# A change to a kernel

A Trainium2 kernel in raw Bass. Each change is traced through the code before it is run; then its result is given, and at the end why.

## The inputs

From the reference program:

~~~python
D_MODEL = 1024
BATCH = 1
SEQ = 2048
DEPTH = 2
N_MIXERS = 2
N_ATTN_LAYERS = (DEPTH + 1) // 2
N_REC_LAYERS = DEPTH // 2
HEAD_DIM = 64
N_HEADS = D_MODEL // HEAD_DIM
N_KV_HEADS = 2
GROUP = N_HEADS // N_KV_HEADS
ATTN_WIDTH = N_HEADS * HEAD_DIM
KV_WIDTH = N_KV_HEADS * HEAD_DIM
ATTN_IN = 2 * ATTN_WIDTH + 2 * KV_WIDTH
WINDOW = 128
ATTN_BLOCK = 128
ROPE_THETA = 500000.0
ROPE_DIM = HEAD_DIM // 4
REC_HEADS = 8
REC_KEY_DIM = 128
REC_VALUE_DIM = D_MODEL // REC_HEADS
FORGET_DIM = REC_HEADS * REC_KEY_DIM
REC_WIDTH = REC_HEADS * REC_VALUE_DIM
REC_IN = 2 * FORGET_DIM + 2 * REC_WIDTH
REC_CHUNK = 32
NORM_EPS = 1e-6
DEPTH_2 = 1
D_MIX = D_MODEL
GLA_HEADS = 4
GLA_DK = 64
GLA_DV = 128
GLA_KW = GLA_HEADS * GLA_DK
GLA_VW = GLA_HEADS * GLA_DV
GLA_GATE_RANK = 16
GLA_TAU = 16.0
GLA_CHUNK = 64
RWKV_HEAD = 64
RWKV_W = D_MIX - GLA_VW
RWKV_HEADS = RWKV_W // RWKV_HEAD
RWKV_DECAY_RANK = 64
RWKV_A_RANK = 64
RWKV_GN_EPS = 64e-5
GLA_IN = sum(GLA_SPLITS)
def setup_inputs(seed=0):
    out = dict(first_inputs(seed))
    for name, value in second_inputs(seed + 1).items():
        if name != "x":
            out[name + "_2"] = value
    return out
def setup_inputs(seed=0):
    import zlib
    import numpy as np
    out = dict(_drawn_inputs(seed))
    spreads = {}
    factors = {'attn_sinks': 5.612,
     'rec_gnorm_w': 3.957,
     'gla_gate_bias_2': 4.971,
     'gla_norm_w_2': 4.459,
     'rwkv_w_up_2': 4.257,
     'rwkv_a0_2': 6.77,
     'rwkv_k_k_2': 4.081,
     'rwkv_k_a_2': 3.382,
     'rwkv_ln_w_2': 4.76,
     'rwkv_ln_b_2': 22.312}
    for name, (base, spread) in spreads.items():
        noise = np.random.default_rng([zlib.crc32(name.encode()), seed]).standard_normal(out[name].shape)
        drawn = base * np.exp(spread * noise) if base else spread * noise
        out[name] = __import__('jax').numpy.asarray(drawn.astype(out[name].dtype))
    for name, factor in factors.items():
        out[name] = (out[name] * factor).astype(out[name].dtype)
    return out
~~~

## The kernel

This version passes the check below. Parts that the changes do not touch are left out, as marked.

~~~python
import itertools
from contextlib import ExitStack
import numpy as np
import concourse.bass as bass
from concourse import mybir
F32 = mybir.dt.float32
F32R = mybir.dt.float32r
I32 = mybir.dt.int32
I8 = mybir.dt.int8
ACT = mybir.ActivationFunctionType
ALU = mybir.AluOpType
AX = mybir.AxisListType
P = 128
# ... lines 14 to 17 left out
G = 512
# ... lines 19 to 50 left out
for _name, (_, _, _n) in VECTORS.items():
# ... lines 52 to 58 left out
def constant_tables():
# ... lines 60 to 72 left out
    phases = {
        "common": {"ident": (s == t), "head_ones": (s // HD == t // HD), "ones": np.ones((P, P))},
# ... lines 75 to 96 left out
def bc(ap, axis, n):
# ... lines 98 to 100 left out
    return a.broadcast_to(shape)
# ... lines 102 to 104 left out
    def did(self, name):
        assert self.names[(self.n - self.base) % len(self.names)] == name, (name, self.names)
        self.n += 1
        return self.sem, self.each
    def by(self, name, unit=0):
        assert unit >= 0, (name, unit)
        return self.sem, self.each * (self.base + unit * len(self.names) + self.names.index(name) + 1)
# ... lines 112 to 120 left out
        before = self.order[i - len(self.aps)] if i >= len(self.aps) else None
# ... lines 122 to 132 left out
    for _ in gen:
# ... lines 134 to 142 left out
def act(e, out, a, f, bias=0.0, scale=1.0, accum=None):
    if accum is None:
        return e.activation(out, a, f, bias=bias, scale=scale)
    return e.activation(out, a, f, bias=bias, scale=scale, accum_out=accum)
# ... lines 147 to 150 left out
class Core:
# ... lines 152 to 155 left out
        self.before, self.freed, self.ready, self.moved, self.last_store, self.banks_free, self.head = [], [], [], [], None, [], None
# ... lines 157 to 170 left out
        self.arena = sb("arena", self.arena_words)
# ... lines 172 to 176 left out
    def c(self, name, phase="common"):
        o, w = self.at[phase][name]
        return self.tables[phase][:, o:o + w]
# ... lines 180 to 190 left out
    def room_cut(self, words):
        at = self.used
        return self.room(words), self.arena_cut[:, at:at + words]
    def rooms(self, n, words):
        return [self.room(words) for _ in range(n)]
    def steps(self, name, *names, each=1):
        if name not in self.known:
            self.known[name] = Steps(self.ctx.enter_context(self.nc.semaphore(name)), names, each)
        s = self.known[name]
        s.names, s.base = names, s.n
        if s not in self.every:
            self.every.append(s)
        return s
# ... lines 204 to 206 left out
        self.before = [s.end() for s in self.every if s.n and s not in kept]
# ... lines 208 to 214 left out
    def ln(self, out, a, bias=0.0, scale=1.0):
        if self.table != "ln":
            self.act.preload_act_table_set("natural_log_exp_and_others")
            self.table = "ln"
# ... lines 219 to 229 left out
def norm_steps(k):
    s = {"act": k.steps("norm_squares", "sq"), "dve": k.steps("norm_scale", "mean", "scaled"),
# ... lines 232 to 236 left out
    b, before = banks.take(f"h{half}", tile)
# ... lines 238 to 249 left out
def attention(k):
# ... lines 251 to 262 left out
    w_at = [k.room_cut(2 * 2 * WB) for _ in range(WN)]
# ... lines 264 to 284 left out
    prob, probT = k.rooms(2, QUAD * 2 * P), k.rooms(2, QUAD * 2 * P)
    stat = k.rooms(3, 6 * QUAD)
    th, ub = k.rooms(2, G), k.rooms(2, G)
# ... lines 288 to 392 left out
    def on_sp():
# ... lines 394 to 403 left out
        row = lambda out, src: sp.dma_start(out, src.unsqueeze(0).broadcast_to([P, src.shape[0]]))
# ... lines 405 to 517 left out
    def on_act():
        def rounded(n):
            if n < NG * PAIRS:
                a.wait_ge(*w_got[n % WN].by("in", n // WN))
                act(a, w_hi[n % WN], raw[n % WN], ACT.Copy).then_inc(*w_a.did("hi"))
        def na(t):
# ... lines 524 to 526 left out
            act(a, h_at(t), x_at(t), ACT.Square, accum=st[:, 4 * (t % 4):4 * (t % 4) + 1]).then_inc(*N["act"].did("sq"))
        def cut(g, c):
# ... lines 529 to 532 left out
            act(a, h_hi[g][:, c, :], k.hT[:, c, cols(g)], ACT.Copy).then_inc(*h_a.did("hi"))
# ... lines 534 to 561 left out
        def prep(t):
            for half in range(2):
# ... lines 564 to 566 left out
                act(a, qT[:, half * 512:(half + 1) * 512], banks.at(f"q{half}", t), ACT.Copy).then_inc(*Qa.did(f"q{half}"))
            kv = banks.at("k", t)[:, 0:2 * P].rearrange("p (g t) -> p g t", g=2)
            a.wait_ge(*Qpe.by("k", t))
            act(a, k_pair[t % 2][:, :, 1, :], kv, ACT.Copy)
            act(a, k_pair[(t + 1) % 2][:, :, 0, :], kv, ACT.Copy).then_inc(*Qa.did("k"))
        def scores(u):
            mx, ng, rs, se, dn, rc = stats(u)
            lo = view(u)[3]
            a.wait_ge(*s_v.by("ng", u))
            for h in range(QUAD):
                e = act(a, prob4(u)[:, h, lo:], prob4(u)[:, h, lo:], ACT.Exp, bias=ng[:, h:h + 1], accum=rs[:, h:h + 1])
# ... lines 578 to 580 left out
        def turn(u):
            for s in range(0 if u >= 4 else 1, 2):
# ... lines 583 to 588 left out
                act(a, probT4(u)[:, s], banks.at(f"t{s}", u).rearrange("p (h q) -> p h q", h=QUAD),
                    ACT.Copy).then_inc(*(t1_a if s else t0_a).did("t"))
        in_turn(na=na, lead=lead, cut=cut, fill=fill, angles=angles, prep=prep, scores=scores, turn=turn)
    def on_pool():
# ... lines 593 to 596 left out
        def rest(n):
            if n < NG * PAIRS:
                pool.wait_ge(*w_a.by("hi", n))
                for c in range(2):
                    ins = pool.tensor_tensor(w_lo[n % WN][:, c, :], raw[n % WN][:, c, :], w_hi[n % WN][:, c, :], ALU.subtract)
# ... lines 602 to 611 left out
    def on_dve():
# ... lines 613 to 644 left out
        def na(t):
            s0 = 4 * (t % 4)
            v.wait_ge(*N["act"].by("sq", t))
# ... lines 648 to 653 left out
        def cut(g, c):
            v.wait_ge(*h_a.by("hi", KC * g + c))
            v.tensor_tensor(k.hT_cut[:, c, cols(g)], k.hT[:, c, cols(g)], h_hi[g][:, c, :], ALU.subtract).then_inc(*h_v.did("lo"))
# ... lines 657 to 694 left out
        def rope(t):
# ... lines 696 to 703 left out
            cq, sq = bc(bc(csv[:, t, :], 1, 8), 1, 2), bc(bc(snv[:, t, :], 1, 8), 1, 2)
            v.wait_ge(*r_v.by("b", of_rows * (t // 4) + of_rows - 1))
            for i in range(2):
                v.tensor_tensor(qa[i], q2[i], cq, ALU.mult)
                v.tensor_tensor(qa[2 + i], q2[i], sq, ALU.mult)
# ... lines 709 to 712 left out
            v.tensor_tensor(k2[0], ka[0], ka[3], ALU.subtract)
            v.tensor_tensor(k2[1], ka[1], ka[2], ALU.add)
            v.tensor_tensor(q2[0], qa[0], qa[3], ALU.subtract)
# ... lines 716 to 721 left out
        def divide(u):
            mx, ng, rs, se, dn, rc = stats(u)
            lo = view(u)[3]
            v.wait_ge(*s_a.by("sink", u))
            v.tensor_tensor(dn, rs, se, ALU.add).then_inc(*d_v.did("sum"))
# ... lines 727 to 748 left out
        def scores(u):
            mx, ng, rs, se, dn, rc = stats(u)
# ... lines 751 to 767 left out
            v.tensor_tensor(se, sinks[:, h0:h0 + QUAD], mx, ALU.subtract).then_inc(*s_v.did("se"))
# ... lines 769 to 783 left out
def finish_layer(k, x_in, x_out, w_out, bias, post_w, next_w, last_w, h_out=None, head=None):
# ... lines 785 to 788 left out
    pairs, pairs_cut = (x.rearrange("p (c s n) -> p c s n", c=KC, s=2) for x in k.room_cut(2 * KC * D))
# ... lines 790 to 793 left out
    x_at, y_at, junk, st = k.rooms(2, D), k.rooms(2, D), k.room(D), k.room(16)
# ... lines 795 to 839 left out
    def on_sp():
# ... lines 841 to 869 left out
        for name, at, src in rows:
            sp.dma_start(at, src.unsqueeze(0).broadcast_to([P, D])).then_inc(*r_got.did("in"))
# ... lines 872 to 903 left out
    def on_act():
        def cut(t):
            act(a, part(k.hT_cut, t), part(k.oT, t), ACT.Copy).then_inc(*c_a.did("hi"))
        def rest(t):
            s0, y, x = 8 * (t % 2), y_at[t % 2], x_at[t % 2]
            if y_a is not None:
                for n in range(2):
# ... lines 911 to 913 left out
                    act(a, y[:, n * 512:(n + 1) * 512], banks.at(f"m{n}", t), ACT.Copy).then_inc(*y_a.did(f"y{n}"))
# ... lines 915 to 921 left out
        def rounded(c):
            a.wait_ge(*w_got[c].by("in"))
            act(a, wo_hi[:, c, :], wo[:, c, :], ACT.Copy).then_inc(*w_a.did("hi"))
# ... lines 925 to 936 left out
    def on_pool():
        def cut(t):
            pool.wait_ge(*c_a.by("hi", t))
            pool.tensor_tensor(part(k.oT_cut, t), part(k.oT, t), part(k.hT_cut, t), ALU.subtract).then_inc(*c_p.did("lo"))
# ... lines 941 to 952 left out
    def on_dve():
        def mean(t, which):
            s0 = 8 * (t % 2) + 4 * which
            v.wait_ge(*s_a.by(f"sq{which}", t))
# ... lines 957 to 988 left out
        v.tensor_tensor(part(k.oT_cut, 0), part(k.oT, 0), part(k.hT_cut, 0), ALU.subtract).then_inc(*c_v.did("lo"))
        for n, c in enumerate(early + later):
# ... lines 991 to 993 left out
            v.tensor_tensor(wo_lo[:, c, :], wo[:, c, :], wo_hi[:, c, :], ALU.subtract).then_inc(*w_v.did("lo"))
# ... lines 995 to 1011 left out
class RecurrenceHead:
# ... lines 1013 to 1016 left out
        self.rounded = {i: k.steps(f"wr{i}_rounded", "hi") for i, _ in self.order}
        self.rest = {i: k.steps(f"wr{i}_rest", "lo") for i, _ in self.order}
# ... lines 1019 to 1023 left out
        self.lo = {i: column(k.oT_cut, 2 * n) for n, (i, _) in enumerate(self.order)}
        self.hi = {i: column(k.oT_cut, 2 * n + 1) for n, (i, _) in enumerate(self.order)}
# ... lines 1026 to 1032 left out
    def on_act(self, t):
        a = self.k.act
        if t in (7, 8):
            i = self.order[t - 7][0]
            a.wait_ge(*self.got[i].by("in"))
            act(a, self.hi[i], self.raw[i], ACT.Copy).then_inc(*self.rounded[i].did("hi"))
        if t == 12:
            a.wait_ge(*self.rows_of(3))
            a.wait_ge(*self.products_of(11))
        if t in (12, 13):
            for c in range(4 * (t - 12), 4 * (t - 11)):
                act(a, self.h_hi[:, c, :], self.h[:, c, :], ACT.Copy).then_inc(*self.h_a.did("hi"))
    def on_pool(self, t):
        pool = self.k.pool
        if 8 <= t < 12:
            i = self.order[(t - 8) // 2][0]
            if t % 2 == 0:
                pool.wait_ge(*self.rounded[i].by("hi"))
            for quarter in (2 * (t % 2), 2 * (t % 2) + 1):
                c = slice(2 * quarter, 2 * quarter + 2)
                ins = pool.tensor_tensor(self.lo[i][:, c, :], self.raw[i][:, c, :], self.hi[i][:, c, :], ALU.subtract)
            if t % 2:
                ins.then_inc(*self.rest[i].did("lo"))
    def on_dve(self, t):
        v = self.k.dve
        for c in {12: (0, 1), 13: (2, 3, 4), 14: (5, 6, 7)}.get(t, ()):
            v.wait_ge(*self.h_a.by("hi", c))
            v.tensor_tensor(self.h_lo[:, c, :], self.h[:, c, :], self.h_hi[:, c, :], ALU.subtract).then_inc(*self.h_v.did("lo"))
    def on_pe(self, t, last_use):
        pe = self.k.pe
        if t < NT - 1:
            return
        for n, (i, name) in enumerate(self.order):
            pe.wait_ge(*last_use(n))
            pe.wait_ge(*self.rest[i].by("lo"))
            for c in range(KC):
                if n == 0:
                    pe.wait_ge(*self.h_v.by("lo", c))
                ins = product(pe, self.k.bank[n], (self.hi[i][:, c, :], self.lo[i][:, c, :]),
                              (self.h_hi[:, c, :], self.h_lo[:, c, :]), start=(c == 0), stop=(c == KC - 1))
            ins.then_inc(*self.products.did(name))
def recurrence(k):
    freed, head, banks_free = k.freed, k.head, k.banks_free
    early = [i for i, _ in head.order]
    k.phase(head.kept)
    nc, pe, a, v, pool, sp = k.nc, k.pe, k.act, k.dve, k.pool, k.sp
    w_in = k.ins["rec_w_in"][0]
    heads = D // RK
    w_at = [k.room_cut(2 * KC * RK) for _ in range(4)]
    raw = [x[0].rearrange("p (s c n) -> p s c n", s=2, c=KC)[:, 0] for x in w_at]
# ... lines 1083 to 1089 stand in the diff
    k.tables["recurrence"] = k.room(w)
    width = LEVELS * G // 2
    sel, sel_at = k.room(width // 4).bitcast(I8), k.oT[:, 0:4, G:G + width // 4]
    kept = k.room(heads * RK)
    lb = k.room(8 * KC)
    l0, l1, lm, bb, ab, nb = (lb[:, i * KC:(i + 1) * KC] for i in range(6))
    gn = k.room(1)
    fb, kb = Banks(k.bank[0:4]), Banks(k.bank[4:8])
    visits = [(half, h) for half in range(2) for h in range(heads)]
    UN = 2 * len(visits)
    unit = lambda u: (visits[u // 2][1], 2 * visits[u // 2][0] + u % 2)
    hi_of = lambda g: (k.oT_cut if g < NG // 2 else k.hT_cut)[:, :, ((g + NG // 2) % NG) * G:((g + NG // 2) % NG + 1) * G]
    cols = lambda g: slice(g * G, (g + 1) * G)
    view = lambda ap, H: ap.rearrange("p (n a i) -> p n a i", a=2, i=H)
    v4 = lambda ap: split_of(ap, 4)
    own = lambda make, at: [at[i] if i in at else make(i) for i in range(4)]
    w_got = own(lambda i: k.loads(f"wr{i}_loaded"), head.got)
    t_got, sel_got = k.loads("table_loaded"), k.loads("select_loaded")
    w_a = own(lambda i: k.steps(f"wr{i}_rounded", "hi"), head.rounded)
# ... lines 1109 to 1115 stand in the diff
    Fa = k.steps("front_scalar", "thf", "lg", "thq", "dx", "thz", "v")
# ... lines 1117 to 1125 stand in the diff
        s, name = at[kind]
        return s.by(name, u)
    def taken_back(kind, u):
        at = {"diag": (Bv, "diag"), "vt": (Ba, "vt"), "kt": (Bv, "kt"), "ds": (Bv, "st3"), "o": (Bv, "on"), "norm": (Ba, "ln")}
        s, name = at[kind] if kind in at else (Bv, kind)
        return s.by(name, u)
    def in_turn(front, back):
        run(front(0))
        for u in range(UN):
            merge((front(u + 1) if u + 1 < UN else None, 33), (back(u), 28))
    pieces = ((1, "f"), (0, "q"), (3, "z"), (2, "v"))
    name_of = dict(pieces)
    def turns(u):
        return unit(u + 1)[1] if u + 1 < UN and unit(u + 1)[0] == 0 else None
# ... lines 1140 to 1145 stand in the diff
                sp.wait_ge(*Fpe.by(name_of[i], 2 * visit - 1))
            h = visits[visit][1]
            sp.dma_start(raw[i], k.columns_of(w_in, i * D + h * RK, RK)).then_inc(*w_got[i].did("in"))
        for done in freed:
            sp.wait_ge(*done)
        for i, _ in pieces:
            if i not in early:
                load(i, 0)
        k.before.append(k.last_store())
        k.settle(sp)
        sp.dma_start(k.tables["recurrence"], k.ins["table"][:, o:o + w]).then_inc(*t_got.did("in"))
        sp.dma_start(sel_at, k.ins["select"].rearrange("p (a n) -> p a n", a=4)).then_inc(*sel_got.did("in"))
        for visit in range(1, len(visits)):
            for i, _ in pieces:
                load(i, visit)
    def on_pe():
        def project(i, name, u):
            h, g = unit(u)
            hi, lo = (head.hi[i], head.lo[i]) if u < 2 and i in early else (w_hi[i], w_lo[i])
            b, before = fb.take(name, u)
            if u % 2 == 0:
                pe.wait_ge(*w_p[i].by("lo", u // 2))
            if before is not None:
                pe.wait_ge(*taken_front(*before))
            for c in range(KC):
                if h == 0 and i == 1:
                    pe.wait_ge(*h_v.by("lo", g * KC + c))
                ins = product(pe, b, (hi[:, c, :], lo[:, c, :]), (hi_of(g)[:, c, :], k.hT_cut[:, c, cols(g)]),
                              start=(c == 0), stop=(c == KC - 1))
                if c == KC - 1:
                    ins.then_inc(*Fpe.did(name))
                yield
        def front(u):
            for i, name in pieces:
                if u or i not in early:
                    yield from project(i, name, u)
            if u == 0:
                pe.wait_ge(*banks_free[1])
        def back(u):
            h, g = unit(u)
            q, kk, vv = q_at[u % 2], k_at[u % 2], v_at[u % 2]
            yield
            b, before = kb.take("diag", u)
# ... lines 1189 to 1194 left out
            ins.then_inc(*Bpe.did("diag"))
            yield
            b, before = kb.take("vt", u)
# ... lines 1198 to 1203 left out
            ins.then_inc(*Bpe.did("vt"))
            yield
            for l in range(LEVELS):
# ... lines 1207 to 1210 left out
                e = e0_at if l == 0 else e_of(u, l - 1)
# ... lines 1212 to 1219 left out
                S = P if H == CH else LOW
                for i in range(G // W):
                    first, t0 = i * W % P, i * W
                    ins = pe.matmul(b[first:first + S, t0 // 2:(t0 + W) // 2], e[:, t0:t0 + S], view(e[:, t0:t0 + W], H)[:, :, 1, :],
                                    start=True, stop=True)
                ins.then_inc(*Bpe.did(f"l{l}"))
                if l in (2, 5):
                    for _ in range(3):
                        yield
            yield
            b, before = kb.take("kt", u)
            pe.wait_ge(*Bv.by("dk", u))
            if before is not None:
                pe.wait_ge(*taken_back(*before))
            for j in range(4):
                sl = slice(j * P, (j + 1) * P)
                ins = pe.transpose(b[:, sl], d_of(u, 6)[:, sl], k.c("ident"))
            ins.then_inc(*Bpe.did("kt"))
            for _ in range(4):
                yield
            b, before = kb.take("ds", u)
            pe.wait_ge(*Bv.by("kt", u))
            pe.wait_ge(*Ba.by("vt", u))
            if before is not None:
                pe.wait_ge(*taken_back(*before))
            for j in range(4):
                sl = slice(j * P, (j + 1) * P)
                ins = pe.matmul(b[:, sl], kt_at[:, sl], vv[:, sl], start=True, stop=True)
            ins.then_inc(*Bpe.did("ds"))
            for _ in range(3):
                yield
            b, before = kb.take("o", u)
            pe.wait_ge(*Bv.by("s6", u))
            if before is not None:
                pe.wait_ge(*taken_back(*before))
            for j in range(4):
                sl = slice(j * P, (j + 1) * P)
                old = old_state(u, j)
                ins = pe.matmul(b[:, sl], vv[:, sl], sc_at[:, sl], start=True, stop=old is None)
                if old is not None:
                    if j:
                        pe.wait_ge(*Bv.by(f"st{j - 1}", u))
                    ins = pe.matmul(b[:, sl], old, qt_at[:, sl], start=False, stop=True)
# ... lines 1263 to 1276 stand in the diff
    places = {}
    def place_states():
        i = 0
        for u in range(UN):
            h, g = unit(u)
            for j in range(4):
                if j == 3 and g == NG // 2 - 1:
                    places[u, j] = kept[:, h * RK:(h + 1) * RK]
                else:
                    places[u, j] = state[i % 5]
                    i += 1
    def old_state(u, j):
        h, g = unit(u)
        if j:
            return places[u, j - 1]
        if g == 0:
            return None
        return kept[:, h * RK:(h + 1) * RK] if g == NG // 2 else places[u - 1, 3]
    def on_act():
        def split(i, visit):
            a.wait_ge(*w_got[i].by("in", visit))
            act(a, w_hi[i], raw[i], ACT.Copy).then_inc(*w_a[i].did("hi"))
        def round_h(g, c, after=None):
            if after is not None:
                a.wait_ge(*Fpe.by("v", after))
            act(a, hi_of(g)[:, c, :], k.hT[:, c, cols(g)], ACT.Copy).then_inc(*h_a.did("hi"))
        def front(u):
            h, g = unit(u)
            visit = u // 2
            for t in range(33):
                if t == 1 and u % 2 == 0 and u:
                    split(3, visit)
                if t == 8:
                    a.wait_ge(*Fpe.by("f", u))
                    if u:
                        a.wait_ge(*Fv.by("b", u - 1))
                    else:
                        a.wait_ge(*set_v.by("ab"))
                    k.tanh(tf_at, fb.at("f", u), scale=0.5).then_inc(*Fa.did("thf"))
                    a.wait_ge(*Fa.by("thf", u))
                    k.ln(lg_at, tf_at, bias=ab[:, h:h + 1], scale=bb[:, h:h + 1]).then_inc(*Fa.did("lg"))
                if t == 16:
                    a.wait_ge(*Fpe.by("q", u))
# ... lines 1320 to 1324 left out
                if t == 17 and u % 2 and u + 1 < UN:
                    split(1, visit + 1)
                if t == 23:
                    a.wait_ge(*Fp.by("d", u))
                    act(a, e0_at, e0_at, ACT.Exp).then_inc(*Fa.did("dx"))
                if t == 24:
                    a.wait_ge(*Fpe.by("z", u))
                    if u:
                        a.wait_ge(*Bpe.by("vt", u - 1))
                    k.tanh(th(u, 1), fb.at("z", u), scale=0.5).then_inc(*Fa.did("thz"))
                if t == 25 and u % 2 and u + 1 < UN:
                    split(0, visit + 1)
                if 25 <= t and turns(u) is not None:
                    round_h(turns(u), t - 25, u - 1 if u else None)
                yield
            a.wait_ge(*Fv.by("q", u))
            a.wait_ge(*Fpe.by("v", u))
            act(a, th(u, 2), fb.at("v", u), ACT.Copy).then_inc(*Fa.did("v"))
        def level(u, l):
            a.wait_ge(*Bp.by(f"d{l}", u))
            act(a, d_of(u, l - 1), d_of(u, l - 1), ACT.Exp).then_inc(*Ba.did(f"dx{l}"))
        def back(u):
            h, g = unit(u)
            level(u, 1)
            yield
            yield
            yield
            for l in range(LEVELS):
                if l + 2 < LEVELS:
                    level(u, l + 2)
                    yield
                    if l == 0:
                        a.wait_ge(*Bpe.by("vt", u))
                        act(a, v_at[u % 2], kb.at("vt", u), ACT.Copy).then_inc(*Ba.did("vt"))
                elif l + 2 == LEVELS:
                    if u:
                        a.wait_ge(*Bv.by("st3", u - 1))
                    act(a, eb_at, b_at[u % 2], ACT.Exp).then_inc(*Ba.did("eb"))
                    a.wait_ge(*Bp.by("dk", u))
                    act(a, d_of(u, 6), d_of(u, 6), ACT.Exp).then_inc(*Ba.did("dk"))
                    yield
                yield
            for _ in range(9):
# ... lines 1368 to 1384 stand in the diff
        act(a, l1, l1, ACT.Exp).then_inc(*set_a.did("l1"))
        in_turn(front, back)
    def on_pool():
        def split(i, visit, quarter):
            c = slice(2 * quarter, 2 * quarter + 2)
            if quarter == 0:
                pool.wait_ge(*w_a[i].by("hi", visit))
            ins = pool.tensor_tensor(w_lo[i][:, c, :], raw[i][:, c, :], w_hi[i][:, c, :], ALU.subtract)
            if quarter == 3:
                ins.then_inc(*w_p[i].did("lo"))
        def differences(u, l, d):
            H = 1 << l
            b4, d4 = view(b_at[u % 2], H), view(d, H)
            ref = bc(b4[:, :, 0, H - 1], 2, H)
            pool.tensor_tensor(d4[:, :, 0, :], ref, b4[:, :, 0, :], ALU.subtract)
            return pool.tensor_tensor(d4[:, :, 1, :], b4[:, :, 1, :], ref, ALU.subtract)
        def front(u):
            visit = u // 2
            for t in range(33):
                if u % 2 == 0 and u:
                    if t in (2, 5, 8, 11):
                        split(3, visit, (t - 2) // 3)
                    if 18 <= t < 22:
                        split(2, visit, t - 18)
                if u % 2 and u + 1 < UN:
                    if 18 <= t < 22:
                        split(1, visit + 1, t - 18)
                    if 26 <= t < 30:
                        split(0, visit + 1, t - 26)
                if t == 22:
                    pool.wait_ge(*Fv.by("b", u))
                    if u:
                        pool.wait_ge(*Bpe.by("l0", u - 1))
                    differences(u, 0, e0_at).then_inc(*Fp.did("d"))
                yield
        def level(u, l):
            if l == 1 and u:
                pool.wait_ge(*Bv.by("e2_6", u - 1))
            if l == 2 and u:
                pool.wait_ge(*Bpe.by("kt", u - 1))
            if l == 3 and u:
                pool.wait_ge(*Bv.by("on", u - 1))
            if l >= 4:
                pool.wait_ge(*Bv.by(f"e2_{l - 3}", u))
            differences(u, l, d_of(u, l - 1)).then_inc(*Bp.did(f"d{l}"))
        def back(u):
# ... lines 1431 to 1434 left out
            for l in range(LEVELS):
# ... lines 1436 to 1438 left out
                elif l + 2 == LEVELS:
                    b = b_at[u % 2]
                    pool.wait_ge(*Bv.by("e2_4", u))
                    pool.tensor_tensor(v4(d_of(u, 6)), bc(v4(b)[:, :, P - 1], 2, P), v4(b), ALU.subtract).then_inc(*Bp.did("dk"))
# ... lines 1443 to 1446 left out
        for i, _ in pieces:
# ... lines 1448 to 1452 left out
    def on_dve():
        def rest_h(g, c):
            v.wait_ge(*h_a.by("hi", g * KC + c))
            v.tensor_tensor(k.hT_cut[:, c, cols(g)], k.hT[:, c, cols(g)], hi_of(g)[:, c, :],
                            ALU.subtract).then_inc(*h_v.did("lo"))
        def front(u):
            h, g = unit(u)
            q, kk, b, z = q_at[u % 2], k_at[u % 2], b_at[u % 2], z_at[u % 2]
            for t in range(33):
# ... lines 1462 to 1469 left out
                if t == 25:
                    v.wait_ge(*Fa.by("dx", u))
# ... lines 1472 to 1482 left out
            v.tensor_tensor(e4[:, :, 0, :], d4[:, :, 0, :], view(k_at[u % 2], H)[:, :, 0, :], ALU.mult).then_inc(*s.did(first))
            v.tensor_tensor(e4[:, :, 1, :], d4[:, :, 1, :], view(q_at[u % 2], H)[:, :, 1, :], ALU.mult).then_inc(*s.did(second))
        def level(u, l):
            v.wait_ge(*Ba.by(f"dx{l}", u))
            halves(u, l, e_of(u, l - 1), d_of(u, l - 1), Bv, f"e1_{l}", f"e2_{l}")
        def back(u):
            h, g = unit(u)
            q, kk, b, z = q_at[u % 2], k_at[u % 2], b_at[u % 2], z_at[u % 2]
            level(u, 1)
            yield
            v.wait_ge(*Bpe.by("diag", u))
            v.tensor_tensor(v4(sc_at), v4(kb.at("diag", u)), bc(k.c("ident"), 1, 4), ALU.mult).then_inc(*Bv.did("diag"))
            yield
            yield
            for l in range(LEVELS):
                H = 1 << l
                if l + 2 < LEVELS:
                    level(u, l + 2)
                    yield
                elif l + 2 == LEVELS:
                    d = d_of(u, 6)
                    v.wait_ge(*Ba.by("eb", u))
                    v.tensor_tensor(qt_at, q, eb_at, ALU.mult).then_inc(*Bv.did("qt"))
                    v.wait_ge(*Ba.by("dk", u))
                    v.tensor_tensor(d, d, kk, ALU.mult).then_inc(*Bv.did("dk"))
                    yield
                v.wait_ge(*Bpe.by(f"l{l}", u))
                v.wait_ge(*Bv.by(f"s{l - 1}" if l else "diag", u))
                v.copy_predicated(out=view(sc_at, H)[:, :, 1, :],
                                  mask=sel[:, l * G // 2:(l + 1) * G // 2].rearrange("p (n i) -> p n i", i=H),
                                  data=kb.at(f"s{l}", u)[:, 0:G // 2].rearrange("p (n i) -> p n i", i=H)).then_inc(*Bv.did(f"s{l}"))
                yield
            v.wait_ge(*Bpe.by("kt", u))
            v.tensor_copy(kt_at, kb.at("kt", u)).then_inc(*Bv.did("kt"))
            for _ in range(4):
                yield
            bs = kb.at("ds", u)
            v.wait_ge(*Bpe.by("ds", u))
            for j in range(4):
                sl, old, new = slice(j * P, (j + 1) * P), old_state(u, j), places[u, j]
                if j:
                    v.wait_ge(*Bv.by(f"st{j - 1}", u))
                if old is None:
# ... lines 1526 to 1532 stand in the diff
            v.wait_ge(*Bv.by("on", u))
            if u == 0:
                v.wait_ge(*Fpe.by("q", 1))
            stt(v, k.oT[:, h, cols(g)], e_of(u, 6), gn, z, ALU.mult, ALU.mult).then_inc(*Bv.did("out"))
            yield
        k.settle(v)
        v.wait_ge(*t_got.by("in"))
        v.wait_ge(*sel_got.by("in"))
        v.tensor_copy(sel.rearrange("p (a n) -> p a n", a=4), sel_at).then_inc(*set_v.did("sel"))
        v.tensor_copy(l0, k.cols("lb0")).then_inc(*set_v.did("lb0"))
        v.tensor_copy(l1, k.cols("lb1")).then_inc(*set_v.did("lb1"))
        v.tensor_copy(gn, k.cols("rec_gn")).then_inc(*set_v.did("gn"))
        v.wait_ge(*set_v.by("gn"))
        ts(v, gn, gn, 0.5, ALU.mult).then_inc(*set_v.did("half"))
        v.tensor_tensor(lm, l0, l1, ALU.max).then_inc(*set_v.did("max"))
        v.wait_ge(*set_v.by("max"))
        v.tensor_tensor(l0, l0, lm, ALU.subtract).then_inc(*set_v.did("x0"))
        v.tensor_tensor(l1, l1, lm, ALU.subtract).then_inc(*set_v.did("x1"))
        v.wait_ge(*set_a.by("l1"))
        v.tensor_tensor(lm, l0, l1, ALU.add).then_inc(*set_v.did("sum"))
        v.wait_ge(*set_v.by("sum"))
        v.reciprocal(lm, lm).then_inc(*set_v.did("rc"))
        v.wait_ge(*set_v.by("rc"))
        v.tensor_tensor(l1, l1, lm, ALU.mult).then_inc(*set_v.did("share"))
        v.wait_ge(*set_v.by("share"))
        ts(v, bb, l1, -0.5, ALU.mult, 0.5, ALU.add).then_inc(*set_v.did("bb"))
        v.wait_ge(*set_v.by("bb"))
        ts(v, nb, bb, -1.0, ALU.mult).then_inc(*set_v.did("nb"))
        ts(v, ab, l1, 1e-7, ALU.max).then_inc(*set_v.did("least"))
        v.wait_ge(*set_v.by("least"))
        v.tensor_tensor(ab, ab, bb, ALU.add).then_inc(*set_v.did("ab"))
        in_turn(front, back)
    place_states()
    on_sp()
    on_pe()
    on_act()
    on_pool()
    on_dve()
    k.freed = [(i, Fpe.by(name, UN - 1)) for i, name in pieces]
    k.ready = [Fpe.by("v", UN - 2), Bv.by("out", UN // 2 - 1)]
def gla(k):
    freed = k.freed
    k.phase()
    nc, pe, a, v, pool, sp = k.nc, k.pe, k.act, k.dve, k.pool, k.sp
    w_in = k.ins["w_in_2"][0]
    fb, kb = Banks(k.bank[0:3]), Banks(k.bank[3:8])
    wide = k.room_cut(4 * KC * P)
    w_at = [k.room_cut(2 * KC * P) for _ in range(3)]
# ... lines 1581 to 1592 left out
    q_at, eb_at, v_at = (k.rooms(2, n) for n in (G, G, 2 * G))
    ki_at, ks_at, kt_at, sc_at, s_at = k.room(G), k.room(G), k.room(G), k.rooms(2, G), k.room(8 * P)
    n_at, kept = k.rooms(2, G), k.rooms(2, P)
# ... lines 1596 to 1621 left out
    Fa = k.steps("gla_front_scalar", "abs", "ex", "lp", "eb", "en", "v0", "es", "v1", "th0", "th1")
    Fv = k.steps("gla_front_vector", "low", "gate", "b", "ki", "ks", "q", "z0", "z1")
    Fp = k.steps("gla_front_pool", "es")
    Bpe = k.steps("gla_back_products", "kt", "s", "d", "o", "n0", "n1")
    Ba = k.steps("gla_back_scalar", "kt", "sq0", "sq1", "ln0", "rs0", "ln1", "rs1")
    Bv = k.steps("gla_back_vector", "s0", "s1", "st0", *(f"st{i}" for i in range(1, 9)), "on0", "out0", "on1", "out1")
# ... lines 1628 to 1633 left out
    def taken_back(kind, u):
        at = {"kt": (Ba, "kt"), "s0": (Bv, "s0"), "s1": (Bv, "s1"), "d0": (Bv, "st8"), "d1": (Bv, "st8"),
              "o0": (Bv, "on0"), "o1": (Bv, "on1"), "n0": (Ba, "ln0"), "n1": (Ba, "ln1")}
# ... lines 1637 to 1686 left out
    def on_pe():
# ... lines 1688 to 1751 left out
        def back(u):
            g, p = units[u]
            yield
            b = back_bank("kt", u)
# ... lines 1756 to 1758 left out
            ins.then_inc(*Bpe.did("kt"))
# ... lines 1760 to 1765 left out
            ins.then_inc(*Bpe.did("s"))
            yield
            b2 = [back_bank(f"d{h}", u) for h in range(2)]
            pe.wait_ge(*Ba.by("kt", u))
# ... lines 1770 to 1776 left out
            ins.then_inc(*Bpe.did("d"))
# ... lines 1778 to 1794 left out
            ins.then_inc(*Bpe.did("o"))
            yield
            yield
            for h in range(2):
                b = back_bank(f"n{h}", u)
                pe.wait_ge(*Ba.by(f"sq{h}", u))
                pe.matmul(b, k.c("ones"), n_at[h], start=True, stop=True).then_inc(*Bpe.did(f"n{h}"))
# ... lines 1802 to 1804 left out
    def on_act():
        def split(n):
            if n < BN:
# ... lines 1808 to 1810 left out
                act(a, w_hi[n % 3], raw[n % 3], ACT.Copy).then_inc(*w_a.did("hi"))
# ... lines 1812 to 1818 left out
        def wide_split(u):
# ... lines 1820 to 1824 left out
            act(a, v_hi, v_raw, ACT.Copy).then_inc(*wv_a.did("hi"))
        def round_h(g, c):
            if g in (1, 2):
                a.wait_ge(*Fpe.by("z1" if c == KC - 1 else f"z1_{c}", 2 * g - 1))
            act(a, hi_of(g, c), k.hT[:, c, cols_of(g)], ACT.Copy).then_inc(*h_a.did("hi"))
# ... lines 1830 to 1833 left out
        def low_kept(g):
# ... lines 1835 to 1837 left out
            act(a, low, fb.at("low", g), ACT.Copy).then_inc(*l_a.did("low"))
        def front(u):
            g, p = units[u]
            def gate():
# ... lines 1842 to 1848 left out
                k.ln(t1, t1, bias=1.0).then_inc(*Fa.did("lp"))
            def decays():
# ... lines 1851 to 1853 left out
                act(a, eb_at[u % 2], b_at, ACT.Exp, scale=1.0 / 16).then_inc(*Fa.did("eb"))
# ... lines 1855 to 1862 left out
            for n in range(2):
# ... lines 1864 to 1870 left out
                if u >= 2 and n == 0:
                    a.wait_ge(*Bpe.by("o", u - 2))
                act(a, vvv(u)[:, 2 * n:2 * n + 2, :], fb.at(f"v{n}", u).rearrange("p (u n) -> p u n", u=2),
                    ACT.Copy).then_inc(*Fa.did(f"v{n}"))
# ... lines 1875 to 1892 left out
        def back(u):
            yield
            a.wait_ge(*Bpe.by("kt", u))
            act(a, kt_at, kb.at("kt", u), ACT.Copy).then_inc(*Ba.did("kt"))
            for _ in range(4 + units[u][1]):
                yield
            a.wait_ge(*Bpe.by("o", u))
            for h in range(2):
                if u:
                    a.wait_ge(*Bv.by(f"out{h}", u - 1))
                act(a, n_at[h], kb.at(f"o{h}", u), ACT.Square).then_inc(*Ba.did(f"sq{h}"))
            yield
            yield
            for h in range(2):
                a.wait_ge(*Bpe.by(f"n{h}", u))
                k.ln(n_at[h], kb.at(f"n{h}", u), bias=k.eps_col(EPS), scale=1.0 / P).then_inc(*Ba.did(f"ln{h}"))
                a.wait_ge(*Ba.by(f"ln{h}", u))
                act(a, n_at[h], n_at[h], ACT.Exp, scale=-0.5).then_inc(*Ba.did(f"rs{h}"))
# ... lines 1911 to 1918 left out
    def on_pool():
        def split(n):
            if n < BN:
                pool.wait_ge(*w_a.by("hi", n))
                for c in range(0, KC, 2):
                    ins = pool.tensor_tensor(w_lo[n % 3][:, c:c + 2, :], raw[n % 3][:, c:c + 2, :], w_hi[n % 3][:, c:c + 2, :], ALU.subtract)
# ... lines 1925 to 1932 left out
        def wide_split(u, chunks):
# ... lines 1934 to 1936 left out
            for c in chunks:
                pool.tensor_tensor(v_lo[:, c, :], v_raw[:, c, :], v_hi[:, c, :], ALU.subtract).then_inc(*wv_p.did(f"lo{c}"))
        def front(u):
            yield
            for i in range(16):
                if i == 5:
# ... lines 1943 to 1945 left out
                    pool.tensor_tensor(c8(es), bc(c8(b_at)[:, :, CH - 1], 2, CH), c8(b_at), ALU.subtract).then_inc(*Fp.did("es"))
# ... lines 1947 to 1958 left out
    def on_dve():
# ... lines 1960 to 1962 left out
        def rest_h(g, c):
            v.wait_ge(*h_a.by("hi", g * KC + c))
            v.tensor_tensor(lo_of(g, c), k.hT[:, c, cols_of(g)], hi_of(g, c), ALU.subtract).then_inc(*h_v.did("lo"))
# ... lines 1966 to 1970 left out
        def front(u):
# ... lines 1972 to 1975 left out
            def sums():
                v.wait_ge(*Fa.by("lp", u))
                v.wait_ge(*Fv.by("low", u))
                v.tensor_tensor(t2, t2, t1, ALU.subtract).then_inc(*Fv.did("gate"))
# ... lines 1980 to 1993 left out
            if u:
                v.wait_ge(*Bpe.by("s", u - 1))
# ... lines 1996 to 1999 left out
            if u >= 2:
                v.wait_ge(*Bpe.by("o", u - 2))
# ... lines 2002 to 2014 left out
        def back(u):
# ... lines 2016 to 2018 left out
            v.wait_ge(*Bpe.by("s", u))
            if u:
                v.wait_ge(*Bpe.by("o", u - 1))
# ... lines 2022 to 2027 left out
            v.tensor_copy(s3[:, 0, :], first).then_inc(*Bv.did("st0"))
            v.wait_ge(*Bpe.by("d", u))
# ... lines 2030 to 2035 left out
            for h in range(2):
                yield
                v.wait_ge(*Ba.by(f"rs{h}", u))
                v.tensor_tensor(n_at[h], kb.at(f"o{h}", u), n_at[h], ALU.mult).then_inc(*Bv.did(f"on{h}"))
                v.wait_ge(*Bv.by(f"on{h}", u))
# ... lines 2041 to 2065 left out
def delta_rule(k, h_saved):
# ... lines 2067 to 2079 left out
    rooms = lambda n, words: [room(words) for _ in range(n)]
    w_at = [k.room_cut(2 * KC * P) for _ in range(3)]
# ... lines 2082 to 2091 left out
    ends, left = rooms(4, 8), room(16)
    kept, ring = rooms(4, CH), rooms(8, CH)
    sh = room(G + 1)
    kf, r_at, gl, av, kat, tz = (room(G) for _ in range(6))
    vf_at = rooms(2, G)
    b_at, sq, kk_at, rk_at, tt, eb, en = (room(G) for _ in range(7))
    ar_at, beta, kappa, bon_at = rooms(2, 2 * G), room(G), room(G), rooms(3, G)
    SW = G // 2
    tm_at, rh_at, m_at, xz_at = rooms(2, 3 * SW), rooms(2, 2 * SW), rooms(2, 4 * SW), rooms(2, 2 * SW)
    t1_at, wu_at = rooms(2, SW), room(2 * SW)
    gt_at, bu_at, rp_at, yi_at = (rooms(2, SW) for _ in range(4))
# ... lines 2103 to 2136 left out
    Fa = k.steps("d_front_scalar", "k0", "k1", "k2", "w0", "a0", "gl", "kat", "av", "sq", "r0", "r1", "r2", "ln", "rs",
                 "al", "eb", "en", "end", "v0", "v1", "v2", "z")
# ... lines 2139 to 2147 left out
    Ca = k.steps("d_carry_scalar", "sq", "ln", "rs")
    Cv = k.steps("d_carry_vector", "s0", "s1", "s2", "s3", "y", "mu", "yn", "ylw", "ybn", "out")
    def taken(kind, n):
        at = {"w": (g_v, "w"), "w0": (Fa, "w0"), "a0": (Fa, "a0"), "z": (Fv, "z"), "r": (Fv, "r"), "k": (Fv, "k"), "v": (Fv, "v"),
# ... lines 2152 to 2156 left out
              "c": (Cv, "s3"), "y": (Cv, "y"), "mean": (Cv, "mu"), "var": (Ca, "ln")}
# ... lines 2158 to 2208 left out
    def on_pe():
# ... lines 2210 to 2216 left out
        def block(kind, g, p, steps, mid={}):
# ... lines 2218 to 2232 left out
        def front(i):
# ... lines 2234 to 2249 left out
            def squares():
                b = bank(cb, "ss", u)
                pe.wait_ge(*Fa.by("sq", u))
                mm(b, k.c("head_ones"), sq, start=True, stop=True).then_inc(*Fpe.did("ss"))
# ... lines 2254 to 2368 left out
        def carry(s):
# ... lines 2370 to 2394 left out
            pe.wait_ge(*Ca.by("sq", s))
# ... lines 2396 to 2398 left out
    def on_act():
        def split(n):
            if n < len(blocks):
# ... lines 2402 to 2404 left out
                act(a, w_hi[n % 3], raw[n % 3], ACT.Copy).then_inc(*w_a.did("hi"))
# ... lines 2406 to 2413 left out
        def round_h(g, c):
# ... lines 2415 to 2418 left out
            act(a, hi_of(g, c), k.hT[:, c, cols_of(g)], ACT.Copy).then_inc(*h_a.did("hi"))
# ... lines 2420 to 2423 left out
        def shifted(kind, b, slot, j, steps, tag, before, after):
            if before is not None:
                a.wait_ge(*before)
            act(a, sh[:, 0:1], left[:, slot:slot + 1], ACT.Copy).then_inc(*steps.did(f"{tag}0"))
# ... lines 2428 to 2431 left out
        def front(i):
# ... lines 2433 to 2441 left out
            def roots():
                a.wait_ge(*Fv.by("max", u))
                k.ln(sq, sq).then_inc(*Fa.did("ln"))
                a.wait_ge(*Fa.by("ln", u))
                act(a, sq, sq, ACT.Exp, bias=k.eps_col(NINE_LN2), scale=-0.5).then_inc(*Fa.did("rs"))
            def decays():
# ... lines 2448 to 2451 left out
                act(a, eb, b_at, ACT.Exp).then_inc(*Fa.did("eb"))
# ... lines 2453 to 2455 left out
                a.wait_ge(*Fa.by("eb", u))
                act(a, ends[u % 4], eb.rearrange("p (n t) -> p n t", t=CH)[:, :, CH - 1], ACT.Copy).then_inc(*Fa.did("end"))
            if i % 2 == 0:
# ... lines 2459 to 2472 left out
                act(a, gl, gl, ACT.Copy, bias=-c_ln, scale=-c_ln).then_inc(*Fa.did("gl"))
# ... lines 2474 to 2476 left out
                act(a, av, av, ACT.Copy, bias=0.5, scale=0.5).then_inc(*Fa.did("av"))
                a.wait_ge(*Fv.by("k", u))
                act(a, sq, kf, ACT.Square, scale=col("kk", p)).then_inc(*Fa.did("sq"))
# ... lines 2480 to 2490 left out
        def scores(s):
# ... lines 2492 to 2494 left out
            act(a, rh4(s)[:, :, :, 0:64], sb.at("tr0", s)[:, 0:SW].rearrange("p (j h t) -> p j h t", j=2, h=2), ACT.Copy).then_inc(*Sa.did("a"))
            act(a, tm_at[s % 2][:, 0:SW], sb.at("tr0", s)[:, SW:2 * SW], ACT.Copy).then_inc(*Sa.did("be"))
            act(a, tm_at[s % 2][:, SW:3 * SW], sb.at("tr1", s), ACT.Copy).then_inc(*Sa.did("kv"))
            yield
        def solve(s):
            a.wait_ge(*Vpe.by("lk", s))
            act(a, rh4(s)[:, :, :, 64:128], sb.at("lk", s)[:, 0:SW].rearrange("p (j h t) -> p j h t", j=2, h=2), ACT.Copy).then_inc(*Va.did("lk"))
# ... lines 2502 to 2504 left out
            act(a, wu_at, sb.at("wu", s), ACT.Copy).then_inc(*Va.did("wu"))
# ... lines 2506 to 2510 left out
            for c in range(2):
                act(a, jct(yi_at[s % 2])[:, :, c], sb.at(f"ry{c}", s)[:, P:2 * P].rearrange("p (j t) -> p j t", j=2),
                    ACT.Copy).then_inc(*Va.did(f"yi{c}"))
            yield
        def carry(s):
# ... lines 2516 to 2518 left out
            act(a, sq_at, y_at, ACT.Square).then_inc(*Ca.did("sq"))
            yield
            a.wait_ge(*Cpe.by("var", s))
            k.ln(sq_at, cb.at("var", s)[:, 0:SW], bias=k.eps_col(GN_EPS), scale=1.0 / HD).then_inc(*Ca.did("ln"))
            a.wait_ge(*Ca.by("ln", s))
            act(a, sq_at, sq_at, ACT.Exp, scale=-0.5).then_inc(*Ca.did("rs"))
# ... lines 2525 to 2532 left out
    def on_pool():
        def split(n):
            if n < len(blocks):
                pool.wait_ge(*w_a.by("hi", n))
                for c in range(0, KC, 2):
                    ins = pool.tensor_tensor(w_lo[n % 3][:, c:c + 2, :], raw[n % 3][:, c:c + 2, :], w_hi[n % 3][:, c:c + 2, :], ALU.subtract)
# ... lines 2539 to 2547 left out
        def front(i):
            u = i // 2
            g, p = groups[u]
            def before_decay():
# ... lines 2552 to 2554 left out
                pool.tensor_tensor(tt, b_at, gl, ALU.subtract).then_inc(*Fp.did("t"))
# ... lines 2556 to 2573 left out
    def on_dve():
        def rest_h(g, c):
# ... lines 2576 to 2578 left out
            v.tensor_tensor(lo_of(g, c), k.hT[:, c, cols_of(g)], hi_of(g, c), ALU.subtract).then_inc(*h_v.did("lo"))
# ... lines 2580 to 2590 left out
        def front(i):
# ... lines 2592 to 2604 left out
            def most():
                v.wait_ge(*Fpe.by("ss", u))
                ts(v, sq, cb.at("ss", u), 1e-24, ALU.max, 2.0 ** 18, ALU.mult).then_inc(*Fv.did("max"))
            def unit_keys():
                v.wait_ge(*Fa.by("rs", u))
                v.wait_ge(*Fv.by("r", u))
                stt(v, kk_at, kf, col("kk", p), sq, ALU.mult, ALU.mult).then_inc(*Fv.did("kk"))
                stt(v, rk_at, r_at, col("rk", p), kat, ALU.mult, ALU.mult).then_inc(*Fv.did("rkp"))
            def reads():
# ... lines 2614 to 2617 left out
                v.wait_ge(*Fa.by("eb", u))
                for c in range(2):
                    v.tensor_tensor(swapped(ar[1], 1 - c), swapped(r_at, c), swapped(eb, c), ALU.mult).then_inc(*Fv.did(f"rho{c}"))
# ... lines 2621 to 2631 left out
            if i % 2 == 0:
# ... lines 2633 to 2639 left out
                if u:
                    v.wait_ge(*Fa.by("sq", u - 1))
# ... lines 2642 to 2703 left out
        def carry(s):
# ... lines 2705 to 2718 left out
            v.wait_ge(*Ca.by("rs", s))
# ... lines 2720 to 2792 left out
~~~

## The check

Each version is built for the chip and then run in the instruction-level simulator with its race detector on. The run must end, and the outputs must be finite and agree with the reference within bounds. A version can fail by a data race, a semaphore race, a deadlock, NaN or inf, wrong values, a read of memory that it has not written, or a refusal by the build. The simulator fills memory that was never written with NaN and refuses most reads of bytes that still belong to an earlier tile.

## Change 1, to the kernel above

~~~diff
--- before.py
+++ after.py
@@ -1083,7 +1083,10 @@
     w_lo, w_hi = ([x[1].rearrange("p (s c n) -> p s c n", s=2, c=KC)[:, s] for x in w_at] for s in range(2))
     q_at, k_at, b_at, z_at, v_at, th_at = (k.rooms(2, G) for _ in range(6))
     tf_at, lg_at = k.room(G), k.room(G)
-    d_at, e_at = k.rooms(3, G), k.rooms(3, G)
+    d_two, e_two = [k.room_cut(G) for _ in range(3)], [k.room_cut(G) for _ in range(3)]
+    d_at, d_cut, e_at, e_cut = ([x[i] for x in two] for two in (d_two, e_two) for i in range(2))
+    ones_1 = k.room_cut(2)[1]
+    ones_cut = ones_1[:, 0:1].broadcast_to([P, P])
     sc_at, eb_at, qt_at, kt_at, e0_at = (k.room(G) for _ in range(5))
     state = k.rooms(5, RK)
     o, w = k.spans["recurrence"]
@@ -1109,7 +1112,7 @@
     w_p = own(lambda i: k.steps(f"wr{i}_rest", "lo"), head.rest)
     h_a, h_v = head.h_a, head.h_v
     set_v = k.steps("bounds_prepared", "sel", "lb0", "lb1", "gn", "half", "max", "x0", "x1", "sum", "rc", "share", "bb", "nb", "least", "ab")
-    set_a = k.steps("bounds_exp", "l0", "l1")
+    set_a = k.steps("bounds_exp", "ones", "l0", "l1")
     Fpe = head.products
     fb.take("f", 0)
     fb.take("q", 0)
@@ -1117,9 +1120,9 @@
     Fv = k.steps("front_vector", "k", "b", "q", "e1", "e2", "z")
     Fp = k.steps("front_pool", "d")
     Bpe = k.steps("back_products", "diag", "vt", *(f"l{l}" for l in range(LEVELS)), "kt", "ds", "o", "norm")
-    Ba = k.steps("back_scalar", "dx1", "dx2", "vt", *(f"dx{l}" for l in range(3, 7)), "eb", "dk", "sq", "ln", "rs")
+    Ba = k.steps("back_scalar", "dx1", "dx2", "vt", *(f"dx{l}" for l in range(3, 7)), "eb", "dk", "sq", "hi", "ln", "rs")
     Bv = k.steps("back_vector", "e1_1", "e2_1", "diag", *(x for l in range(5) for x in (f"e1_{l + 2}", f"e2_{l + 2}", f"s{l}")),
-                 "qt", "dk", "s5", "s6", "kt", "st0", "st1", "st2", "st3", "on", "out")
+                 "qt", "dk", "s5", "s6", "kt", "st0", "st1", "st2", "st3", "lo", "on", "out")
     Bp = k.steps("back_pool", *(f"d{l}" for l in range(1, 7)), "dk")
     def taken_front(kind, u):
         at = {"q": (Fv, "q"), "z": (Fv, "z"), "f": (Fa, "thf"), "v": (Fa, "v")}
@@ -1140,6 +1143,7 @@
     th = lambda u, i: th_at[(3 * u + i) % 2]
     d_of = lambda u, i: d_at[(8 * u + i) % 3]
     e_of = lambda u, i: e_at[(7 * u + i) % 3]
+    sq_hi, sq_lo = lambda u: d_cut[(8 * u + 7) % 3], lambda u: e_cut[(7 * u + 6) % 3]
     def on_sp():
         def load(i, visit):
             if visit:
@@ -1263,14 +1267,16 @@
                 if j == 1:
                     yield
             ins.then_inc(*Bpe.did("o"))
-            yield
-            yield
+            for _ in range(3):
+                yield
             b, before = kb.take("norm", u)
-            pe.wait_ge(*Ba.by("sq", u))
+            pe.wait_ge(*Bv.by("lo", u))
+            if u == 0:
+                pe.wait_ge(*set_a.by("ones"))
             if before is not None:
                 pe.wait_ge(*taken_back(*before))
-            pe.matmul(b, k.c("ones"), e_of(u, 6), start=True, stop=True).then_inc(*Bpe.did("norm"))
-            yield
+            pe.matmul(b, ones_cut, sq_hi(u), start=True, stop=False)
+            pe.matmul(b, ones_cut, sq_lo(u), start=False, stop=True).then_inc(*Bpe.did("norm"))
             yield
         pe.wait_ge(*banks_free[0])
         in_turn(front, back)
@@ -1368,17 +1374,19 @@
                 yield
             a.wait_ge(*Bpe.by("o", u))
             act(a, e_of(u, 6), kb.at("o", u), ACT.Square).then_inc(*Ba.did("sq"))
-            yield
-            yield
+            a.wait_ge(*Ba.by("sq", u))
+            act(a, sq_hi(u), e_of(u, 6), ACT.Copy).then_inc(*Ba.did("hi"))
+            for _ in range(3):
+                yield
             a.wait_ge(*Bpe.by("norm", u))
             k.ln(d_of(u, 7), kb.at("norm", u), bias=k.eps_col(4 * EPS), scale=1.0 / P).then_inc(*Ba.did("ln"))
             a.wait_ge(*Ba.by("ln", u))
             act(a, d_of(u, 7), d_of(u, 7), ACT.Exp, scale=-0.5).then_inc(*Ba.did("rs"))
-            yield
         for i, _ in pieces:
             if i not in early:
                 split(i, 0)
         k.settle(a)
+        act(a, ones_1, k.c("ones")[:, 0:2], ACT.Copy).then_inc(*set_a.did("ones"))
         a.wait_ge(*set_v.by("x0"))
         act(a, l0, l0, ACT.Exp).then_inc(*set_a.did("l0"))
         a.wait_ge(*set_v.by("x1"))
@@ -1526,7 +1534,11 @@
                     v.tensor_copy(new, bs[:, sl]).then_inc(*Bv.did(f"st{j}"))
                 else:
                     stt(v, new, old, eb_at[:, j * P + P - 1:j * P + P], bs[:, sl], ALU.mult, ALU.add).then_inc(*Bv.did(f"st{j}"))
-            for _ in range(7):
+            for _ in range(5):
+                yield
+            v.wait_ge(*Ba.by("hi", u))
+            v.tensor_tensor(sq_lo(u), e_of(u, 6), sq_hi(u), ALU.subtract).then_inc(*Bv.did("lo"))
+            for _ in range(2):
                 yield
             v.wait_ge(*Ba.by("rs", u))
             v.tensor_tensor(e_of(u, 6), kb.at("o", u), d_of(u, 7), ALU.mult).then_inc(*Bv.did("on"))
~~~

### Trace

1. Hunks in order.
 - 1083: `d_at`, `e_at` become `room_cut` pairs, with new views `d_cut`, `e_cut`; a 2-word room `ones_1`; and `ones_cut`, a [P,1] to [P,P] broadcast.
 - 1109: `set_a` gains "ones" in first place.
 - 1117: `Ba` gains "hi" after "sq"; `Bv` gains "lo" after "st3".
 - 1140: `sq_hi(u)` is `d_cut[(8u+7)%3]`, `sq_lo(u)` is `e_cut[(7u+6)%3]`.
 - 1263: PE makes the norm from two products and waits on `Bv` "lo" instead of `Ba` "sq"; yields 2+2 become 3+1.
 - 1368: ACT adds the "hi" copy; yields 2+1 become 3+0; the "ones" copy joins the setup.
 - 1526: DVE adds the "lo" subtraction; 7 yields become 5+2.

2. Python and layout. The generator runs `two` outermost and `i` innermost, so the lists come out as d, d cut, e, e cut, matching the four targets. A lambda body stops at a comma, so the `sq_hi, sq_lo` line makes two functions. `room_cut` reserves the same words as `room`, so only `ones_1` adds space, 8 bytes per partition. `w_at` is allocated before it and keeps its place, so the weight columns in it do not move.

3. Aliasing. `return self.room(words), self.arena_cut[:, at:at + words]` gives two views of the same words. `sq_lo(u)` therefore lies on `e_of(u, 6)`, and `sq_hi(u)` on `d_of(u, 7)`. For u=0 they are e slot 0 and d slot 1; for u=1, e slot 13%3=1 and d slot 15%3=0; for u=15, e slot 111%3=0 and d slot 127%3=1. The in-place subtraction has equal element addresses on both sides, as `w_lo` over `raw` has.

4. Is the d slot free when "hi" writes it, earlier than `ln` used to? Its earlier tenant is `d_of(u, 4)`, level 5 (8u+4 and 8u+7 agree modulo 3). DVE reads it for e1_5 and e2_5. "hi" follows `a.wait_ge(*Bpe.by("o", u))`; PE's "o" waits `Bv.by("s6", u)`. `Bv` is one counter in DVE issue order, and s6 has a count beyond e2_5, so both reads are complete. The next tenant is `d_of(u+1, 2)` (8u+10), written by Pool at level 3 behind `pool.wait_ge(*Bv.by("on", u - 1))`. Since "on" waits "rs", which follows "norm", that write is after every use. Slot 8u+6, which the kt transposes read, is a different one.

5. The e slot: "sq" writes it; ACT waits `Ba.by("sq", u)` before the copy; DVE waits `Ba.by("hi", u)` before overwriting. So both the square and its reader have finished. PE's wait on "lo" covers both operands, because "lo" itself waited for "hi". `ln` overwrites d only after `Bpe.by("norm", u)`, and the increment is on the second product; TensorE products complete in program order. "on" overwrites e after "rs". No pair is left unordered here.

6. Removed wait: PE's direct wait on "sq". It survives through hi and lo. The norm bank still waits for its previous tenant through `taken_back(*before)`, and one `take("norm", u)` remains, so the four-bank rotation is unchanged. The first product has `start=True, stop=False`, the second `start=False, stop=True`, on the same 512 columns: the Trainium skill's PSUM page has exactly this chain, the first clearing the written bits and the second adding.

7. Counter order. ACT issues eb, dk, sq, hi, ln, rs; DVE issues st3, lo, on, out; both agree with the new names, so `did` accepts them. For `set_a`, ACT issues ones, l0, l1. Would `v.wait_ge(*set_a.by("l1"))` pass early? `by` uses the name's index, now 2, so it asks for three increments.

8. Do the moved positions make a cycle? DVE back with 7 levels: 3 yields, then 13, then 4, hence 20 at the state updates; 5 more put "lo" at 25, 2 more put "on" at 27, and the total is 28. ACT: 3+13+9=25 at sq and hi, then 3, so `ln` is at 28, after the last yield. PE's replaced tail keeps its sum of 4, norm one yield from the end, "o" three before that. If PE's total is 28 like the others, norm is at 27 and "o" at 24; some of its earlier yields are left out.

9. Chain in the middle trip: o (PE 24), hi (ACT 25), lo (DVE 25), norm (PE 27), rs (ACT 28), on (DVE 27). DVE's "on" now stands before ACT's `ln` in position. Does ACT need anything from DVE lying after "on"? By then ACT's `front(u + 1)` is nearly or wholly issued. Its late DVE wait is `Fv.by("q", u)` in its tail; `Fv` has q ahead of e1, and e1 is at t=25, about back position 21, before "on". The other tail wait is `Fpe.by("v", u)`: the last v product precedes PE's 32nd front yield, near back position 26, and v waits for weights and the earlier bank tenant, not "on" of this trip. `round_h` waits on an earlier v. No cycle appears.

10. Before "lo", DVE's front work up to about t=29 waits for ACT's exponent at t=23, thz at t=24 and rounded parts. ACT reaches these without needing "lo", since its first dependence on "lo" is `ln`. ACT's "hi" needs PE's "o", which needs st2 at DVE position 20. Last trip: with no front the chain is plain. First trip: PE also waits for "ones", which ACT issues in setup before `in_turn`.

11. Work after the last yield: is ACT's `ln` lost? ACT's printed front already does the "v" copy after its 33 yields, and that copy is needed, so the merge exhausts generators.

12. `ones_1`: written after `k.settle(a)`, both words; column 0 is read after `set_a.by("ones")`. The source is in the common table, which earlier phases use; its load wait is left out.

13. Operand legality. `ones_cut` has column step 0 and 128 columns, on partition dim 0 with the ordinary row step. The TensorE page of the Trainium skill puts fast weight load's column steps at -1,023 to 1,024, which includes 0; for this reduced dtype specifically, the skill does not say. The copy into the cut view rounds on write, as `hi_of` and `w_hi` do, and DVE's subtraction writes the cut view as `rest_h` does. The moving width is 512 fp32, one bank.

14. Values: ones are exact after rounding; hi plus the rounded remainder restores nearly the whole square, so the sum stays close to fp32.

15. Weighing: no fault was found. The riskiest new access is the in-place "lo" over the squares, closed by `v.wait_ge(*Ba.by("hi", u))` and then `pe.wait_ge(*Bv.by("lo", u))`. The remaining doubts are the zero-step stationary operand and the later `ln` position. The forecast is a pass.

Verdict before the run: it passes the check (chance of passing: 83 in 100).

### Result

The version passed the check. It also gave the right result on a Trainium2 chip.

## Why change 1 passed

A near version read memory that it had not written, or went out of bounds:

~~~text
RuntimeError: Attempt to read data for sbuf tensor arena (id: 13) accessed memory that's potentially conflicting with
  - arena_cut_51 (line 175, 
~~~

From that version to this one:

~~~diff
--- before.py
+++ after.py
@@ -1538,5 +1538,5 @@
                 yield
             v.wait_ge(*Ba.by("hi", u))
-            v.tensor_tensor(sq_lo(u), e_of(u, 6), d_of(u, 7), ALU.subtract).then_inc(*Bv.did("lo"))
+            v.tensor_tensor(sq_lo(u), e_of(u, 6), sq_hi(u), ALU.subtract).then_inc(*Bv.did("lo"))
             for _ in range(2):
                 yield
~~~

`room_cut` returns two views of the same words, one from `arena` and one from `arena_cut`. The new split puts the rounded squares in `sq_hi(u)`, a cut view lying on the slot that `d_of(u, 7)` names in the plain arena. ACT writes them under the cut name, `act(a, sq_hi(u), e_of(u, 6), ACT.Copy)`. The easiest place to break is therefore the next read, on DVE.

The passing line keeps the name: `v.tensor_tensor(sq_lo(u), e_of(u, 6), sq_hi(u), ALU.subtract)`. The near version differs only in reading `d_of(u, 7)` there. Its message refuses a read of `arena` as conflicting with `arena_cut_51`; the two versions differ in this operand alone, so this is the read refused. The wait on `Ba.by("hi", u)` stands in both versions, so ordering did not decide it.

The rule comes from the message and the check's refusal of most reads of bytes belonging to another tile: in this simulator, a read such as this one must use the name under which the bytes were last written. The other accesses keep to it. `e_of(u, 6)` is read under the name that the square wrote; PE reads `sq_hi` and `sq_lo`; `ln` rewrites `d_of(u, 7)` as plain arena before `Exp` reads it. No chip result is given for the near version.

The trace in hindsight. The forecast was right. Steps 4 to 6 decided it, closing the slot reuse and the chain sq, hi, lo, norm through counters and waits. Step 3 saw the two views of the same words but never asked under which name DVE reads the rounded squares, which is what the near version breaks. Step 8 took PE's total of 28 as a condition, because yields may stand in left-out lines; step 12 left the table load's wait unseen. The result settles, for this run, the later `ln` position and, with the chip's right result, the zero-step stationary operand `ones_cut`.

To carry over. When a change makes a second name for the same words, as `room_cut` does, check for each read that it uses the name of the last write to those bytes, besides checking the waits.
